# A change to a kernel

A Trainium2 kernel in Tile for eight cores. Each change is traced through the code before it is run; then its result is given, and at the end why.

## The inputs

From the reference program:

~~~python
D_MODEL = 1024
BATCH = 1
SEQ = 4096
DEPTH = 1
HEAD_DIM = 64
ATTN_WIDTH = D_MODEL // 2
N_ATTN_HEADS = ATTN_WIDTH // HEAD_DIM
SG_WIDTH = D_MODEL // 2
SG_GROUP_DIM = 64
N_SG_GROUPS = SG_WIDTH // SG_GROUP_DIM
SG_CHUNK = 128
MEM_WIDTH = D_MODEL // 2
N_MEM_HEADS = 4
MEM_HEAD_DIM = MEM_WIDTH // N_MEM_HEADS
N_MEM = 256
D_MIX = ATTN_WIDTH + SG_WIDTH + MEM_WIDTH
IN_WIDTHS = (ATTN_WIDTH, ATTN_WIDTH, ATTN_WIDTH, ATTN_WIDTH,
             2 * SG_WIDTH, SG_WIDTH,
             MEM_WIDTH, MEM_WIDTH)
IN_WIDTH = sum(IN_WIDTHS)
DILATED_CONFIGS = ((128, 1), (512, 4), (2048, 16))
BAND_BLOCK = 64
N_REL_BUCKETS = 32
REL_MAX_DISTANCE = 1024
EPS = 1e-6
NEG_BIG = -1e30
kernel_name = "hybrid_dilated_sgu_memory_layer"
_first_inputs = setup_float32
_narrow_inputs = setup_float32
~~~

The reference program's inputs, by name, type and shape, before any split over the cores:

~~~text
x: bfloat16 [1, 4096, 1024]
mem: bfloat16 [1, 256, 1024]
norm_g: bfloat16 [1, 1024]
mem_norm_g: bfloat16 [1, 1024]
w_in: bfloat16 [1, 1024, 4608]
sg_ln_g: bfloat16 [1, 512]
sg_ln_b: bfloat16 [1, 512]
sg_w: bfloat16 [1, 8, 128, 128]
sg_b: bfloat16 [1, 8, 128]
w_mem_kv: bfloat16 [1, 1024, 1024]
w_out: bfloat16 [1, 1536, 1024]
rel_bias: bfloat16 [32, 8]
final_norm_g: bfloat16 [1024]
~~~

## The kernel

This version passes the check below.

~~~python
import math
from contextlib import ExitStack
import ml_dtypes
import numpy as np
import concourse.bass as bass
from concourse import mybir
from concourse.libnrt import PhysicalAddress, get_dma_mask_from_physical, logical_to_physical_core_id
F32 = mybir.dt.float32
BF = mybir.dt.bfloat16
ACT = mybir.ActivationFunctionType
ALU = mybir.AluOpType
AX = mybir.AxisListType
BIG = 1.0e30
BRK = -1.0
GROUPS = [list(range(8))]
CFG = ((1, 1, 32), (4, 4, 8), (16, 16, 2))
def input_shard_spec():
    all8 = ("core_a", "core_b", "hbm")
    return {"rel_bias": (None, all8), "w_mem_kv": (None, None, all8)}
def _bucket(rel):
    half, max_exact = 16, 8
    ret = (rel > 0).astype(np.int32) * half
    n = np.abs(rel)
    large = max_exact + (np.log(np.maximum(n, 1).astype(np.float32) / max_exact)
                         / math.log(1024 / max_exact) * (half - max_exact)).astype(np.int32)
    large = np.minimum(large, half - 1)
    return (ret + np.where(n < max_exact, n, large)).astype(np.int32)
def _onehot():
    oh = np.zeros((32, 3 * 129), np.float32)
    rel = np.arange(129) - 64
    for c, (d, _, _) in enumerate(CFG):
        b = _bucket(rel * d)
        oh[b, c * 129 + np.arange(129)] = 1.0
    return oh
def kernel(tc, ins, outs):
    ET = mybir.EngineType
    with tc.manual_schedule(engines={ET.PE, ET.DVE, ET.Activation, ET.SP, ET.Pool}):
        _body(tc, ins, outs)
def send_rows(tc, ogs, prepare):
    nc = tc.nc
    full = list(ogs)
    with tc.collective(replica_groups=GROUPS, shared_outs=full, sems=len(ogs), alternate_barrier_sems=True) as cc:
        cc.wait_entry_barrier(synchronizes=full)
        ob = prepare()
        for part in range(len(ogs)):
            for arm in tc.SwitchCoreId([mybir.EngineType.Pool], n=512):
                base = arm.logical - arm.logical % 8
                def phys(r):
                    return logical_to_physical_core_id(base + r, arm.node_id_4, trn_type="TRN2")
                masks = [get_dma_mask_from_physical(phys(r), phys(0)) for r in range(8)]
                r = arm.logical % 8
                dst = PhysicalAddress.from_phys(phys(0))
                if part == 0:
                    w = 1024 // len(ogs)
                    for h in range(len(ogs)):
                        cc.remote_dma(ogs[h][:, r, :], ob[:, w * h:w * h + w], remote_sem=cc.sems[h], pid=dst.pnc,
                                      routing_id=arm.pa.rid, dma_engine_mask=masks[r])
                if r == 0:
                    cc.wait_inc(cc.sems[part], sum(bin(m).count("1") for m in masks), acquire=[full[part]])
def _body(tc, ins, outs):
    nc = tc.nc
    x, mem, w_in = ins["x"], ins["mem"], ins["w_in"]
    out = outs[0]
    with ExitStack() as st:
        E = st.enter_context
        cst = E(tc.tile_pool(name="cst", bufs=1))
        wp = E(tc.tile_pool(name="wp", bufs=5))
        wop = E(tc.tile_pool(name="wop", bufs=3))
        wk = E(tc.tile_pool(name="wk", bufs=2))
        w1 = E(tc.tile_pool(name="w1", bufs=1))
        wk3 = E(tc.tile_pool(name="wk3", bufs=2))
        wk4 = E(tc.tile_pool(name="wk4", bufs=4))
        pj = E(tc.tile_pool(name="pj", bufs=2, space=bass.MemoryType.PSUM))
        ps = E(tc.tile_pool(name="ps", bufs=3, space=bass.MemoryType.PSUM))
        wk8 = E(tc.tile_pool(name="wk8", bufs=7))
        pt = E(tc.tile_pool(name="pt", bufs=2, space=bass.MemoryType.PSUM))
        po = E(tc.tile_pool(name="po", bufs=1, space=bass.MemoryType.PSUM))
        dr = E(tc.tile_pool(name="dr", bufs=1, space=bass.MemoryType.DRAM))
        eye = nc.inline_tensor(np.eye(128, dtype=np.float32).astype(ml_dtypes.bfloat16))
        oh_d = nc.inline_tensor(_onehot().astype(ml_dtypes.bfloat16))
        ident = cst.tile([128, 128], BF, name="ident")
        nc.scalar.dma_start(out=ident[:], in_=eye[:])
        gT = cst.tile([128, 8], BF, name="gT")
        nc.scalar.dma_start(out=gT[:], in_=ins["norm_g"][0].rearrange("(k p) -> p k", p=128))
        oh = w1.tile([32, 387], BF, name="z")
        nc.scalar.dma_start(out=oh[:], in_=oh_d[:])
        rb = cst.tile([32, 1], BF, name="rb")
        nc.scalar.dma_start(out=rb[:], in_=ins["rel_bias"][:, :])
        mhalf = cst.tile([128, 4], F32, name="mhalf")
        nc.gpsimd.memset(mhalf[:], -0.5)
        pid = nc.sync.partition_id()
        xt = []
        for t in range(4):
            xx = cst.tile([128, 1024], BF, name=f"x{t}")
            nc.sync.dma_start(out=xx[:], in_=x[0, bass.ds(pid * 128 + 1024 * t, 128), :])
            xt.append(xx)
        def wload(c0):
            w = wp.tile([128, 8, 512], BF, name="w")
            nc.sync.dma_start(out=w[:], in_=w_in[0, :, c0:c0 + 512].rearrange("(k p) n -> p k n", p=128))
            return w
        wq = wload(0)
        wk_ = wload(512)
        wv = wload(1024)
        bB1 = wp.tile([128, 4096], BF, name="w")
        sv = bB1[:, 0:2048].rearrange("p (s t e) -> p s t e", s=8, t=4)
        memx = bB1[:, 2048:4096].rearrange("p (m d) -> p m d", m=2)
        sq = wop.tile([64, 8, 512], BF, name="wo")
        sk = wop.tile([64, 8, 512], BF, name="wo")
        bB2 = wop.tile([128, 4096], BF, name="wo")
        hmT = bB2[:, 0:2048].rearrange("p (k m) -> p k m", k=8)
        wm = bB2[:, 2048:3072].rearrange("p (k n) -> p k n", k=8)
        sgw = bB2[:, 3072:4096].rearrange("p (g q) -> p g q", g=8)
        mgT = cst.tile([128, 8], BF, name="mgT")
        nc.sync.dma_start(out=mgT[:], in_=ins["mem_norm_g"][0].rearrange("(k p) -> p k", p=128))
        nc.sync.dma_start(out=memx, in_=mem[0].rearrange("(m p) d -> p m d", p=128))
        nc.sync.dma_start(out=wm, in_=ins["w_mem_kv"][0].rearrange("(k p) n -> p k n", p=128))
        nc.sync.dma_start(out=sgw, in_=ins["sg_w"][0].rearrange("g p q -> p g q"))
        wvv = wload(2560)
        sgb = cst.tile([128, 8], BF, name="sgb")
        nc.sync.dma_start(out=sgb[:], in_=ins["sg_b"][0].rearrange("g p -> p g"))
        lng = cst.tile([128, 512], BF, name="lng")
        lnb = cst.tile([128, 512], BF, name="lnb")
        nc.sync.dma_start(out=lng[:], in_=ins["sg_ln_g"][0:1, :].to_broadcast([128, 512]))
        nc.sync.dma_start(out=lnb[:], in_=ins["sg_ln_b"][0:1, :].to_broadcast([128, 512]))
        def rstd_of(ssq, n, scale, name):
            v = wk.tile([128, n], F32, name=name + "v")
            nc.vector.tensor_scalar(v[:], ssq, scale, 1e-6, ALU.mult, ALU.add)
            r = wk.tile([128, n], F32, name=name + "r")
            nc.gpsimd.tensor_tensor(r[:], v[:], mhalf[:, 0:n], ALU.pow)
            return r
        hT = cst.tile([128, 8, 512], BF, name="hT")
        xr = []
        ssqs = []
        for t in range(4):
            junk = w1.tile([128, 1024], BF, name="junk")
            ssq = wk4.tile([128, 1], F32, name="ssq")
            nc.scalar.activation(junk[:], xt[t][:], ACT.Square, accum_out=ssq[:])
            ssqs.append(ssq)
        def x_rstd(t):
            v = wk4.tile([128, 1], F32, name="xrv")
            nc.vector.tensor_scalar(v[:], ssqs[t][:], 1.0 / 1024, 1e-6, ALU.mult, ALU.add)
            r = wk4.tile([128, 1], F32, name="xrr")
            nc.gpsimd.tensor_tensor(r[:], v[:], mhalf[:, 0:1], ALU.pow)
            xr.append(r)
        tps = {}
        def x_scale(t):
            xs = wk.tile([128, 1024], BF, name="xs")
            nc.vector.tensor_scalar(xs[:], xt[t][:], xr[t][:], None, ALU.mult)
            tp = pt.tile([128, 8, 128], BF, name="pt")
            for k in range(8):
                nc.tensor.transpose(tp[:, k, :], xs[:, 128 * k:128 * k + 128], ident[:])
            tps[t] = tp
        def x_out(t):
            nc.vector.tensor_tensor(hT[:, :, 128 * t:128 * t + 128], tps[t][:],
                                    gT[:].unsqueeze(2).to_broadcast([128, 8, 128]), ALU.mult)
        rbB = wk.tile([32, 128], BF, name="at")
        nc.vector.memset(rbB[:], -1.0)
        gy = cst.tile([128, 8, 512], BF, name="gy")
        vt = gy[:].rearrange("p a b -> p (a b)").bitcast(F32)[:, 0:1152].rearrange("p (c t) -> p c t", c=3)
        nc.gpsimd.memset(vt, BIG)
        V1 = cst.tile([128, 33, 1, 65], BF, name="V1")
        V4 = cst.tile([128, 9, 4, 65], BF, name="V4")
        V16 = cst.tile([128, 3, 16, 65], BF, name="V16")
        Vs = (V1, V4, V16)
        vm = cst.tile([128, 2, 4, 129], BF, name="vm")
        pL = [cst.tile([128, 4, 256], BF, name=f"pL{i}") for i in range(2)]
        def pool_init():
            for V in Vs:
                nc.gpsimd.memset(V[:, :, :, 64:65], 2.0)
                nc.gpsimd.memset(V[0:64, 0, :, 0:64], 0.0)
            for V, m in ((V1, 32), (V4, 8), (V16, 2)):
                nc.gpsimd.memset(V[64:128, m, :, :], 0.0)
            nc.gpsimd.memset(vm[:, :, :, 128:129], 2.0)
            for p in pL:
                nc.gpsimd.memset(p[:, :, 0:64], 0.0)
        x_rstd(0)
        x_rstd(1)
        x_scale(0)
        x_rstd(2)
        x_scale(1)
        x_out(0)
        x_rstd(3)
        x_scale(2)
        x_out(1)
        x_scale(3)
        x_out(2)
        x_out(3)
        pool_init()
        nc.vector.tensor_scalar(rbB[:], rbB[:], rb[:], None, ALU.mult)
        acc = ps.tile([128, 512], F32, name="S")
        nc.tensor.matmul(acc[:, 0:387], rbB[:], oh[:], start=True, stop=True)
        nc.vector.tensor_copy(vt[:, :, 0:129], acc[:, 0:387].rearrange("p (c t) -> p c t", c=3))
        vtd = dr.tile([128 * 1152], F32, name="vtd")
        nc.sync.dma_start(out=vtd[:].rearrange("(p f) -> p f", p=128), in_=vt.rearrange("p c t -> p (c t)"))
        Bt = cst.tile([128, 3, 256], F32, name="Bt")
        for c in range(3):
            a = vtd[384 * c:384 * c + 127 * 1151 + 256]
            src = bass.AP(tensor=a.tensor, offset=a.offset, ap=[[1151, 128], [1, 256]])
            nc.sync.dma_start(out=Bt[:, c, :], in_=src)
        QK2 = cst.tile([128, 2, 4, 8, 128], BF, name="QKT")
        nc.gpsimd.memset(QK2[64:128], 0.0)
        QKT = QK2[0:64]
        V_d = dr.tile([4096, 64], BF, name="V_d")
        mssq = wk.tile([128, 2], F32, name="mssq")
        mxs = {}
        def m_scale(m):
            xs = wk.tile([128, 1024], BF, name="xs")
            nc.vector.tensor_scalar(xs[:], memx[:, m, :], mr[:, m:m + 1], None, ALU.mult)
            mxs[m] = xs
        def m_out(m):
            tp = pt.tile([128, 8, 128], BF, name="pt")
            for k in range(8):
                nc.tensor.transpose(tp[:, k, :], mxs[m][:, 128 * k:128 * k + 128], ident[:])
            nc.vector.tensor_tensor(hmT[:, :, 128 * m:128 * m + 128], tp[:],
                                    mgT[:].unsqueeze(2).to_broadcast([128, 8, 128]), ALU.mult)
        sgT = bB1[:, 2048:3072].rearrange("p (g q) -> p g q", g=8)
        for a, w in ((0, wq), (1, wk_)):
            for b in range(4):
                if a == 1 and b == 0:
                    for m in range(2):
                        junk = w1.tile([128, 1024], BF, name="junk")
                        nc.scalar.activation(junk[:], memx[:, m, :], ACT.Square, accum_out=mssq[:, m:m + 1])
                    mr = rstd_of(mssq[:], 2, 1.0 / 1024, "mr")
                if a == 1 and 1 <= b <= 2:
                    m_scale(b - 1)
                if a == 1 and b >= 2:
                    m_out(b - 2)
                acc = pj.tile([128, 512], F32, name="pj")
                for k in range(8):
                    nc.tensor.matmul(acc[:], w[:, k, 128 * b:128 * b + 128], hT[:, k, :], start=(k == 0), stop=(k == 7))
                sc = -0.125 if a == 0 else 1.0
                nc.scalar.mul((sq, sk)[a][:, 2 * b, :], acc[0:64, :], sc)
                nc.vector.tensor_scalar((sq, sk)[a][:, 2 * b + 1, :], acc[64:128, :], sc, None, ALU.mult)
        with tc.collective(replica_groups=GROUPS, shared_outs=[QKT], sems=1) as cc:
            inc = 0
            for a, src in ((0, sq), (1, sk)):
                inc += cc.remote_dma_broadcast_einops(
                    QKT[:, a], src[:].rearrange("e s (t i) -> e s t i", t=4),
                    remote_sem=cc.sems[0], rearrange="R e S t i -> S e t R i")
            cc.wait_inc(cc.sems[0], inc, acquire=[QKT])
        QTf = QK2[:, 0].rearrange("e t r i -> e (t r i)")
        KTf = QK2[:, 1].rearrange("e t r i -> e (t r i)")
        for t in range(4):
            acc = pj.tile([128, 512], F32, name="pj")
            for k in range(8):
                nc.tensor.matmul(acc[:], hT[:, k, 128 * t:128 * t + 128], wv[:, k, :], start=(k == 0), stop=(k == 7))
            if t == 1:
                tp = pt.tile([128, 8, 128], BF, name="pt")
                for g in range(8):
                    nc.tensor.transpose(tp[:, g, :], sgw[:, g, :], ident[:])
                nc.vector.tensor_copy(sgT, tp[:])
            eng = nc.scalar.copy if t % 2 else nc.vector.tensor_copy
            eng(sv[:, :, t, :], acc[:].rearrange("p (s e) -> p s e", s=8))
        with tc.collective(replica_groups=GROUPS, shared_outs=[V_d[:]], sems=1) as cc:
            inc = cc.remote_dma_broadcast_einops(
                V_d[:].rearrange("(t r p) e -> t r p e", t=4, r=8), sv,
                remote_sem=cc.sems[0], rearrange="R p S t e -> S t R p e")
            cc.wait_inc(cc.sems[0], inc, acquire=[V_d[:]])
        acc = pj.tile([128, 512], F32, name="pj")
        for k in range(8):
            nc.tensor.matmul(acc[:, 0:256], wm[:, k, :], hmT[:, k, :], start=(k == 0), stop=(k == 7))
        kvs = wk.tile([128, 256], BF, name="at")
        nc.scalar.copy(kvs[:], acc[:, 0:256])
        kvT = cst.tile([128, 8, 256], BF, name="kvT")
        with tc.collective(replica_groups=GROUPS, shared_outs=[kvT[:]], sems=1) as cc:
            inc = cc.remote_dma_broadcast_einops(kvT[:], kvs[:], remote_sem=cc.sems[0], repeat="R p m -> S p R m")
            cc.wait_inc(cc.sems[0], inc, acquire=[kvT[:]])
        def proj_half(w, t, acc, half):
            for k in range(4 * half, 4 * half + 4):
                nc.tensor.matmul(acc[:], hT[:, k, 128 * t:128 * t + 128], w[:, k, :], start=(k == 0), stop=(k == 7))
        def proj(w, t):
            acc = pj.tile([128, 512], F32, name="pj")
            proj_half(w, t, acc, 0)
            proj_half(w, t, acc, 1)
            return acc
        ya = [cst.tile([128, 8, 64], BF, name=f"ya{t}") for t in range(4)]
        ym = [gy[:, t, :] for t in range(4)]
        ys = [cst.tile([128, 512], BF, name=f"ys{t}") for t in range(4)]
        ga = [gy[:, 4 + t, :] for t in range(4)]
        wu = wload(2048)
        def mixing(t, vh, u):
            acc = pj.tile([128, 512], F32, name="pj")
            for g in range(8):
                nc.tensor.matmul(acc[:, 64 * g:64 * g + 64], sgT[:, g, :], vh[:, 64 * g:64 * g + 64], start=True, stop=True)
            mx = wk.tile([128, 8, 64], F32, name="tf")
            nc.vector.tensor_tensor(mx[:], acc[:].rearrange("p (g e) -> p g e", g=8), sgb[:].unsqueeze(2).to_broadcast([128, 8, 64]), ALU.add)
            nc.vector.scalar_tensor_tensor(ys[t][:], mx[:].rearrange("p g e -> p (g e)"), 0.5, u[:], ALU.mult, ALU.mult)
        def vv_unit(t):
            vv = wk.tile([128, 512], BF, name="yg")
            nc.scalar.activation(vv[:], proj(wvv, t)[:], ACT.Gelu_apprx_tanh)
            bs = wk.tile([128, 6], F32, name="bs")
            nc.vector.bn_stats(bs[:], vv[:])
            mv = wk.tile([128, 2], F32, name="mv")
            nc.vector.bn_aggr(mv[:], bs[:])
            r = rstd_of(mv[:, 1:2], 1, 1.0, "lr")
            vh = wk.tile([128, 512], BF, name="mpT")
            nc.vector.tensor_scalar(vh[:], vv[:], mv[:, 0:1], r[:], ALU.subtract, ALU.mult)
            nc.vector.tensor_tensor(vh[:], vh[:], lng[:], ALU.mult)
            nc.vector.tensor_tensor(vh[:], vh[:], lnb[:], ALU.add)
            return vh
        def u_unit(t):
            u = wk.tile([128, 512], BF, name="mp")
            nc.scalar.activation(u[:], proj(wu, t)[:], ACT.Gelu_apprx_tanh)
            return u
        vh0 = vv_unit(0)
        vh1 = vv_unit(1)
        wqm = wload(3584)
        wgm = wload(4096)
        for q, (m, p0) in enumerate(((0, 64), (1, 0), (1, 64), (2, 0))):
            nc.sync.dma_start(out=V16[p0:p0 + 64, m, :, 0:64], in_=V_d[1024 * q:1024 * q + 1024].rearrange("(p r) e -> p r e", r=16))
        v4 = V_d[:].rearrange("(m h p r) e -> h r p m e", m=8, h=2, r=4)
        for r4 in range(4):
            nc.sync.dma_start(out=V4[64:128, 0:8, r4, 0:64], in_=v4[0, r4])
            nc.sync.dma_start(out=V4[0:64, 1:9, r4, 0:64], in_=v4[1, r4])
        v1 = V_d[:].rearrange("(m h p) e -> h p m e", h=2, p=64)
        nc.sync.dma_start(out=V1[64:128, 0:32, 0, 0:64], in_=v1[0])
        nc.sync.dma_start(out=V1[0:64, 1:33, 0, 0:64], in_=v1[1])
        u = u_unit(0)
        mixing(0, vh0, u)
        vh2 = vv_unit(2)
        u = u_unit(1)
        mixing(1, vh1, u)
        vh3 = vv_unit(3)
        u = u_unit(2)
        mixing(2, vh2, u)
        u3 = u_unit(3)
        qmT = cst.tile([128, 4, 512], BF, name="qmT")
        def gate_unit(w, t, dst, mul=False):
            acc = pj.tile([128, 512], F32, name="pj")
            proj_half(w, t, acc, 0)
            yield 1.05
            proj_half(w, t, acc, 1)
            th = wk.tile([128, 512], F32, name="tf")
            nc.scalar.activation(th[:], acc[:], ACT.Tanh, scale=0.5)
            yield 1.05
            if mul:
                gb = wk.tile([128, 512], BF, name="yg")
                nc.vector.scalar_tensor_tensor(gb[:], th[:], 1.0, acc[:], ALU.add, ALU.mult)
                nc.gpsimd.tensor_tensor(dst[:], gb[:], dst[:], ALU.mult)
            else:
                nc.vector.scalar_tensor_tensor(dst[:], th[:], 1.0, acc[:], ALU.add, ALU.mult)
            gated.add(id(dst))
        gated = set()
        def qm_unit(h):
            acc = pj.tile([128, 512], F32, name="pj")
            for k in range(8):
                nc.tensor.matmul(acc[:], wqm[:, k, 128 * h:128 * h + 128], hT[:, k, :], start=(k == 0), stop=(k == 7))
                if k == 3:
                    yield 1.05
            nc.scalar.mul(qmT[:, h, :], acc[:], -(128.0 ** -0.5))
            yield 1.05
        def mem_kv_unit():
            tp = pt.tile([128, 8, 128], BF, name="pt")
            for h in range(4):
                for m in range(2):
                    nc.tensor.transpose(tp[:, 4 * m + h, :], kvT[:, 4 + h, 128 * m:128 * m + 128], ident[:])
            for m in range(2):
                nc.vector.tensor_copy(vm[:, m, :, 0:128], tp[:, 4 * m:4 * m + 4, :])
            yield 0.6
        mem_p, mem_pT = {}, {}
        def mem_S(u):
            t, h2 = u // 2, u % 2
            S = ps.tile([128, 2, 256], F32, name="S")
            for hh in range(2):
                h = 2 * h2 + hh
                nc.tensor.matmul(S[:, hh, :], qmT[:, h, 128 * t:128 * t + 128], kvT[:, h, :], start=True, stop=True)
            mt = wk.tile([128, 2], F32, name="mmt")
            nc.vector.tensor_reduce(mt[:], S[:], AX.X, ALU.min)
            p = wk.tile([128, 2, 256], BF, name="mp")
            for hh in range(2):
                nc.scalar.activation(p[:, hh, :], S[:, hh, :], ACT.Exp, bias=mt[:, hh:hh + 1], scale=-1.0)
            mem_p[u] = p
        def mem_T(u):
            p = mem_p.pop(u)
            T = pt.tile([128, 4, 128], BF, name="pt")
            for hh in range(2):
                for m in range(2):
                    nc.tensor.transpose(T[:, 2 * hh + m, :], p[:, hh, 128 * m:128 * m + 128], ident[:])
            pT = wk.tile([128, 4, 128], BF, name="mpT")
            nc.scalar.copy(pT[:], T[:])
            mem_pT[u] = pT
        def mem_O(u):
            t, h2 = u // 2, u % 2
            pT = mem_pT.pop(u)
            o = po.tile([128, 2, 129], F32, name="o")
            for hh in range(2):
                h = 2 * h2 + hh
                for m in range(2):
                    nc.tensor.matmul(o[:, hh, :], pT[:, 2 * hh + m, :], vm[:, m, h, :], start=(m == 0), stop=(m == 1))
            assert id(ym[t]) in gated
            rl = wk.tile([128, 2], F32, name="rl")
            nc.vector.reciprocal(rl[:], o[:, :, 128])
            for hh in range(2):
                h = 2 * h2 + hh
                sl = ym[t][:, 128 * h:128 * h + 128]
                nc.vector.scalar_tensor_tensor(sl, o[:, hh, 0:128], rl[:, hh:hh + 1], sl, ALU.mult, ALU.mult)
        wo = []
        def wo_load(k3):
            w = wop.tile([128, 4, 1024], BF, name="wo")
            nc.sync.dma_start(out=w[:], in_=ins["w_out"][0, 512 * k3:512 * k3 + 512, :].rearrange("(k p) n -> p k n", p=128))
            wo.append(w)
        def filler():
            mixing(3, vh3, u3)
            yield 0.3
            wgs = wload(3072)
            wga = wload(1536)
            for k3 in range(3):
                wo_load(k3)
            yield from qm_unit(0)
            yield from mem_kv_unit()
            for h in range(1, 4):
                yield from qm_unit(h)
            for t in range(3):
                yield from gate_unit(wgm, t, ym[t])
                yield from gate_unit(wgs, t, ys[t], mul=True)
                if t == 0:
                    yield from gate_unit(wga, 0, ga[0])
            yield from gate_unit(wgm, 3, ym[3])
            while 0 not in merged or merged[0] > now[0] - 2:
                yield None
            yield from gateB(0)
            yield from trA(0)
            yield from trB(0)
            accs[0] = [pj.tile([128, 512], F32, name="pj")[:] for _ in range(2)]
            for n in range(2):
                for k in range(12):
                    nc.tensor.matmul(accs[0][n], yTs[0][:, k, :], wo[k // 4][:, k % 4, 512 * n:512 * n + 512], start=(k == 0), stop=(k == 11))
                    if k % 4 == 3:
                        yield 1.05
                        if k == 11:
                            z_add(0, n)
            yield BRK
            yield from norm(0)
            yield from gate_unit(wgs, 3, ys[3], mul=True)
            scale(0)
            yield BRK
            yield from gate_unit(wga, 1, ga[1])
            apply(0)
            yield BRK
            for t in range(2, 4):
                yield from gate_unit(wga, t, ga[t])
            while 1 not in merged or merged[1] > now[0] - 2:
                yield None
            yield from gateB(1)
            yield from trA(1)
            yield from trB(1)
            yield from mmA(1)
            yield from mmB(1)
        mem_at = {}
        w = {}
        yTs, accs, ygs, zs, obs = {}, {}, {}, {}, {}
        def trA(t):
            yT = wk.tile([128, 12, 128], BF, name="yT")
            yTs[t] = yT
            for b, src in ((1, ys[t]), (2, ym[t])):
                tp = pt.tile([128, 4, 128], BF, name="pt")
                for k in range(4):
                    nc.tensor.transpose(tp[:, k, :], src[:, 128 * k:128 * k + 128], ident[:])
                nc.scalar.copy(yT[:, 4 * b:4 * b + 4, :], tp[:])
                yield 0.3
            yield BRK
        def mmA(t):
            if t % 2:
                accs[t] = [pj.tile([128, 512], F32, name="pj")[:] for _ in range(2)]
            else:
                accs[t] = [ps.tile([128, 2, 256], F32, name="S")[:].rearrange("p a b -> p (a b)") for _ in range(2)]
            for n in range(2):
                for k in range(4, 12):
                    nc.tensor.matmul(accs[t][n], yTs[t][:, k, :], wo[k // 4][:, k % 4, 512 * n:512 * n + 512], start=(k == 4), stop=False)
                    if k == 7:
                        yield 1.05
                yield 1.05
        def gateB(t):
            yg = wk.tile([128, 512], BF, name="yg")
            nc.vector.tensor_tensor(yg[:], ya[t][:].rearrange("p r e -> p (r e)"), ga[t][:], ALU.mult)
            ygs[t] = yg
            yield BRK
        def trB(t):
            tp = pt.tile([128, 4, 128], BF, name="pt")
            for k in range(4):
                nc.tensor.transpose(tp[:, k, :], ygs[t][:, 128 * k:128 * k + 128], ident[:])
            nc.scalar.copy(yTs[t][:, 0:4, :], tp[:])
            yield 0.3
            yield BRK
        def mmB(t):
            yT, acc = yTs[t], accs[t]
            for n in range(2):
                sl = slice(512 * n, 512 * n + 512)
                for k in range(4):
                    nc.tensor.matmul(acc[n], yT[:, k, :], wo[0][:, k, sl], start=False, stop=(k == 3))
                yield 1.05
                z_add(t, n)
        def z_add(t, n):
            if n == 0:
                if t % 2:
                    z = hT[:, 0:4, :].rearrange("p a b -> p (a b)").bitcast(F32)
                else:
                    z = w1.tile([128, 1024], F32, name="z")[:]
                zs[t] = (z, wk4.tile([128, 2], F32, name="ssq2"))
            sl = slice(512 * n, 512 * n + 512)
            nc.vector.tensor_tensor(zs[t][0][:, sl], accs[t][n], xt[t][:, sl], ALU.add)
        def norm(t):
            z, ssq = zs[t]
            junk = w1.tile([128, 1024], BF, name="junk")
            for n in range(2):
                sl = slice(512 * n, 512 * n + 512)
                nc.scalar.activation(junk[:, sl], z[:, sl], ACT.Square, scale=1.0 / 32, accum_out=ssq[:, n:n + 1])
            yield BRK
        def scale(t):
            z, ssq = zs[t]
            v = wk.tile([128, 1], F32, name="frv")
            nc.vector.scalar_tensor_tensor(v[:], ssq[:, 0:1], 1e-6, ssq[:, 1:2], ALU.add, ALU.add)
            r = wk.tile([128, 1], F32, name="frr")
            nc.gpsimd.tensor_tensor(r[:], v[:], mhalf[:, 0:1], ALU.pow)
            obs[t] = (wk.tile([128, 1024], BF, name="xs"), r)
        def apply(t):
            ob, r = obs[t]
            z, ssq = zs[t]
            w = 256 if t == 3 else 512
            for n in range(1024 // w):
                sl = slice(w * n, w * n + w)
                nc.vector.scalar_tensor_tensor(ob[:, sl], z[:, sl], r[:], fg[:, sl], ALU.mult, ALU.mult)
        def send(t):
            ogs = [wp.tile([128, 8, 512], BF, name="w")[:] for _ in range(2)]
            np_ = 2
            if t == 3:
                np_ = 4
                ogs = [o.rearrange("p r c -> p (r c)").rearrange("p (h r c) -> p h r c", h=2, r=8)[:, h] for o in ogs for h in range(2)]
            w = 1024 // np_
            if t < 3:
                send_rows(tc, ogs, lambda: obs[t][0])
            else:
                def prepare():
                    scale(3)
                    apply(3)
                    return obs[3][0]
                send_rows(tc, ogs, prepare)
            def store():
                with tc.If(pid == 0):
                    for n in range(np_):
                        nc.sync.dma_start(out=out[0, 1024 * t:1024 * t + 1024, w * n:w * n + w].rearrange("(r p) c -> p r c", p=128), in_=ogs[n])
            events.setdefault(now[0] + 3, []).append(store)
        OD = dr.tile([2, 4096, 34], F32, name="OD")
        Ls = {}
        nl = [0]
        def att_S(c, tiles):
            d, R, NM = CFG[c]
            kind = [(64 if n == 0 else 0, 192 if n == NM - 1 else 256) for r, n in tiles]
            if c == 0:
                t, j0 = tiles[0][1] // 8, tiles[0][1] % 8
                if j0 == 0:
                    Ls[t] = wk.tile([128, 3, 8, 34], F32, name="L")
                os_ = Ls[t][:, 0, j0:j0 + 4, :]
            else:
                os_ = wk8.tile([128, 4, 34], F32, name="os")[:]
            mt = os_[:, :, 33]
            if all(k[0] for k in kind) or all(k[1] == 192 for k in kind):
                p = pL[nl[0] % 2]
                nl[0] += 1
            else:
                p = wk3.tile([128, 4, 256], BF, name="p")
                if kind[0][0]:
                    nc.gpsimd.memset(p[:, 0, 0:64], 0.0)
                if kind[3][1] == 192:
                    nc.gpsimd.memset(p[:, 3, 192:256], 0.0)
            Ss = []
            for h in range(2):
                S = ps.tile([128, 2, 256], F32, name="S")
                Ss.append(S)
                for ii in range(2):
                    r, n = tiles[2 * h + ii]
                    lo, hi = kind[2 * h + ii]
                    q0 = r + d * 128 * n
                    k0 = r + d * (128 * n - 64 + lo)
                    nk = hi - lo
                    nc.tensor.matmul(S[:, ii, lo:hi], QTf[:, q0:q0 + 127 * d + 1:d], KTf[:, k0:k0 + (nk - 1) * d + 1:d], start=True, stop=True)
            for h in range(2):
                s2 = wk4.tile([128, 2, 256], F32, name="s2")
                for ii in range(2):
                    i = 2 * h + ii
                    lo, hi = kind[i]
                    nc.vector.tensor_tensor_reduce(s2[:, ii, lo:hi], Ss[h][:, ii, lo:hi], Bt[:, c, lo:hi], 1.0, 3.0e38, ALU.add, ALU.min, mt[:, i:i + 1])
                    nc.scalar.activation(p[:, i, lo:hi], s2[:, ii, lo:hi], ACT.Exp, bias=mt[:, i:i + 1], scale=-1.0)
            return c, tiles, kind, os_, p
        def att_T(stt):
            c, tiles, kind, os_, p = stt
            T = pt.tile([128, 4, 2, 128], BF, name="pt")
            pT = wk3.tile([128, 4, 2, 128], BF, name="pT")
            for i in range(4):
                lo, hi = kind[i]
                nc.tensor.transpose(T[:, i, 0, :], p[:, i, 0:128], ident[:])
                nc.tensor.transpose(T[:, i, 1, :], p[:, i, 128:256], ident[:])
            nc.vector.tensor_copy(pT[:], T[:])
            return c, tiles, kind, os_, pT
        def att_O(stt):
            c, tiles, kind, os_, pT = stt
            d, R, NM = CFG[c]
            V = Vs[c]
            o = po.tile([128, 4, 65], F32, name="o")
            for i, (r, n) in enumerate(tiles):
                nc.tensor.matmul(o[:, i, :], pT[:, i, 0, :], V[:, n, r, :], start=True, stop=False)
                nc.tensor.matmul(o[:, i, :], pT[:, i, 1, :], V[:, n + 1, r, :], start=False, stop=True)
            nc.scalar.copy(os_[:, :, 0:32].bitcast(BF), o[:, :, 0:64])
            nc.scalar.copy(os_[:, :, 32:33], o[:, :, 64:65])
            if d > 1:
                r0, n0 = tiles[0]
                base = d * 128 * n0
                dst = OD[c - 1, base:base + 128 * d, :].rearrange("(p r) e -> p r e", r=d)[:, r0:r0 + 4, :]
                nc.sync.dma_start(out=dst, in_=os_)
        def merge_load(t):
            for c in (2, 1):
                nc.sync.dma_start(out=Ls[t][:, c], in_=OD[c - 1, 1024 * t:1024 * t + 1024].rearrange("(j p) e -> p j e", p=128))
        def merge(t):
            L = Ls.pop(t)
            lv, tv = L[:, :, :, 32], L[:, :, :, 33]
            ve = nc.vector if t >= 2 else nc.gpsimd
            M = wk.tile([128, 8], F32, name="M")
            nc.vector.tensor_reduce(M[:], tv.rearrange("p c j -> p j c"), AX.X, ALU.min)
            f = wk.tile([128, 3, 8], F32, name="f")
            ve.tensor_tensor(f[:], M[:].unsqueeze(1).to_broadcast([128, 3, 8]), tv, ALU.subtract)
            nc.scalar.activation(f[:], f[:], ACT.Exp)
            yield
            fl = wk.tile([128, 3, 8], F32, name="fl")
            ve.tensor_tensor(fl[:], f[:], lv, ALU.mult)
            ls = wk.tile([128, 8], F32, name="ls")
            ve.tensor_tensor(ls[:], fl[:, 0], fl[:, 1], ALU.add)
            ve.tensor_tensor(ls[:], ls[:], fl[:, 2], ALU.add)
            yield
            nc.vector.reciprocal(ls[:], ls[:])
            ve.tensor_tensor(f[:], f[:], ls[:].unsqueeze(1).to_broadcast([128, 3, 8]), ALU.mult)
            fo = w1.tile([128, 3, 8, 64], BF, name="fo")
            at = wk.tile([128, 8, 64], BF, name="at")
            ve.tensor_tensor(fo[:], L[:, :, :, 0:32].bitcast(BF), f[:].unsqueeze(3).to_broadcast([128, 3, 8, 64]), ALU.mult)
            ve.tensor_tensor(fo[:, 0], fo[:, 0], fo[:, 1], ALU.add)
            ve.tensor_tensor(at[:], fo[:, 0], fo[:, 2], ALU.add)
            with tc.collective(replica_groups=GROUPS, shared_outs=[ya[t][:]], sems=1) as cc:
                inc = cc.remote_dma_broadcast_einops(ya[t][:], at[:], remote_sem=cc.sems[0], rearrange="R p S e -> S p R e")
                cc.wait_inc(cc.sems[0], inc, acquire=[ya[t][:]])
        sched = []
        for t in range(4):
            if t % 2 == 0:
                sched += [(2, [(4 * g + i, t // 2) for i in range(4)], None) for g in range(4)]
            sched += [(1, [(i, 2 * t + g) for i in range(4)], (t, g - 2)) for g in range(2)]
            sched += [(0, [(0, 8 * t + 4 * g + i) for i in range(4)], (t, g)) for g in range(2)]
        fg = cst.tile([128, 1024], BF, name="fg")
        nc.sync.dma_start(out=fg[:], in_=ins["final_norm_g"][:].unsqueeze(0).to_broadcast([128, 1024]))
        merged = {}
        now = [0]
        fill = filler()
        credit = [0.0]
        def run_fill(budget, tail=False):
            credit[0] += budget
            while credit[0] > 0:
                c = next(fill, None)
                if c == BRK:
                    if not tail:
                        break
                    continue
                if c is None:
                    credit[0] = min(credit[0], 0.0)
                    break
                credit[0] -= c
        def right_edges():
            for p in pL:
                nc.gpsimd.memset(p[:, :, 192:256], 0.0)
        events = {8: [right_edges]}
        pend_T = pend_O = None
        n = len(sched)
        PER = 1.8
        def after_O(i, mg):
            if mg is None:
                return
            t, g = mg
            if g == -1:
                merge_load(t)
            elif g == 1 and t < 3:
                def mm():
                    m = merge(t)
                    next(m)
                    yield
                    next(m)
                    yield
                    for _ in m:
                        pass
                    merged[t] = now[0]
                m = mm()
                for k in range(1, 4):
                    events.setdefault(i + k, []).append(lambda: next(m, None))
        for i in range(n):
            now[0] = i
            c, tiles, mg = sched[i]
            cur = att_S(c, tiles) + (mg,)
            for ev in events.pop(i, ()):
                ev()
            run_fill(PER / 2)
            nxt = None
            if i - 3 in mem_at:
                mem_O(mem_at[i - 3])
            u = len(mem_at)
            if u < 8 and id(ym[u // 2]) in gated and i - 1 not in mem_at:
                mem_at[i] = u
                mem_S(mem_at[i])
            if pend_T is not None:
                nxt = att_T(pend_T[:5]) + (pend_T[5],)
            if i - 1 in mem_at:
                mem_T(mem_at[i - 1])
            run_fill(PER / 2)
            if pend_O is not None:
                att_O(pend_O[:5])
                after_O(i, pend_O[5])
            pend_O, pend_T = nxt, cur
        def flush(i):
            for k in sorted(events):
                if k <= i:
                    for ev in events.pop(k):
                        ev()
        def run(*gens):
            for g in gens:
                for _ in g:
                    pass
        now[0] = n
        run_fill(0.6, True)
        last = att_T(pend_T[:5])
        run_fill(0.6, True)
        att_O(pend_O[:5])
        after_O(n, pend_O[5])
        run_fill(0.8, True)
        att_O(last)
        for _ in fill:
            pass
        assert len(mem_at) == 8
        for i in range(n, n + 3):
            if i - 3 in mem_at:
                mem_O(mem_at[i - 3])
            if i - 1 in mem_at:
                mem_T(mem_at[i - 1])
        flush(n + 2)
        m3 = merge(3)
        run(m3, gateB(2), trA(2), norm(1))
        scale(1)
        apply(1)
        send(0)
        run(mmA(2))
        send(1)
        flush(n + 3)
        run(trB(2), mmB(2), norm(2), gateB(3), trA(3))
        scale(2)
        apply(2)
        send(2)
        run(mmA(3), trB(3), mmB(3), norm(3))
        send(3)
        flush(n + 100)
~~~

## The check

Each version is built for the chip and then run in the instruction-level simulator with its race detector on. The run must end, and the outputs must be finite and agree with the reference within bounds. A version can fail by a data race, a semaphore race, a deadlock, NaN or inf, wrong values, a read of memory that it has not written, or a refusal by the build. The simulator fills memory that was never written with NaN and refuses most reads of bytes that still belong to an earlier tile. Tile gives a tile its slot at its first write; tiles of one tag take their slots in the order in which the code first writes them, while other ready work may be reordered; a deadlock over slots is found when the kernel is built. The race detector takes semaphore waits and drains, with what follows from them, as order. Queue order serves between TensorE's matmuls and transposes, except in the row-tile case below; on another engine it does not order a compute instruction's write after an earlier compute instruction's read, whatever the distance. It also counts as data races, when nothing orders them, two engines on one PSUM bank and 32-partition quadrant, reads included; two matmuls from different row tiles of one tiling mode into one bank and quadrant; and two Pool instructions in which different Q7 cores both read or both write the same 16 partitions, the cores being counted from each operand's start partition. A wait on an engine's compute instruction covers its earlier compute instructions. Most reads of SBUF or PSUM bytes last written under another tensor's name are refused, padding included.

## Change 1, to the kernel above

~~~diff
--- before.py
+++ after.py
@@ -82,6 +82,8 @@
         nc.scalar.dma_start(out=ident[:], in_=eye[:])
         gT = cst.tile([128, 8], BF, name="gT")
         nc.scalar.dma_start(out=gT[:], in_=ins["norm_g"][0].rearrange("(k p) -> p k", p=128))
+        gF = cst.tile([128, 8], F32, name="gF")
+        nc.vector.tensor_copy(gF[:], gT[:])
         oh = w1.tile([32, 387], BF, name="z")
         nc.scalar.dma_start(out=oh[:], in_=oh_d[:])
         rb = cst.tile([32, 1], BF, name="rb")
@@ -132,9 +134,12 @@
         xr = []
         ssqs = []
         for t in range(4):
-            junk = w1.tile([128, 1024], BF, name="junk")
+            junk = wk.tile([128, 1024], BF, name="xs") if t == 1 else w1.tile([128, 1024], BF, name="junk")
             ssq = wk4.tile([128, 1], F32, name="ssq")
-            nc.scalar.activation(junk[:], xt[t][:], ACT.Square, accum_out=ssq[:])
+            if t == 1:
+                nc.vector.tensor_tensor_reduce(junk[:], xt[t][:], xt[t][:], 1.0, 0.0, ALU.mult, ALU.add, ssq[:])
+            else:
+                nc.scalar.activation(junk[:], xt[t][:], ACT.Square, accum_out=ssq[:])
             ssqs.append(ssq)
         def x_rstd(t):
             v = wk4.tile([128, 1], F32, name="xrv")
@@ -151,8 +156,11 @@
                 nc.tensor.transpose(tp[:, k, :], xs[:, 128 * k:128 * k + 128], ident[:])
             tps[t] = tp
         def x_out(t):
-            nc.vector.tensor_tensor(hT[:, :, 128 * t:128 * t + 128], tps[t][:],
-                                    gT[:].unsqueeze(2).to_broadcast([128, 8, 128]), ALU.mult)
+            kd = (8, 6, 5, 4)[t]
+            nc.vector.tensor_tensor(hT[:, 0:kd, 128 * t:128 * t + 128], tps[t][:, 0:kd, :],
+                                    gT[:, 0:kd].unsqueeze(2).to_broadcast([128, kd, 128]), ALU.mult)
+            for k in range(kd, 8):
+                nc.scalar.mul(hT[:, k, 128 * t:128 * t + 128], tps[t][:, k, :], gF[:, k:k + 1])
         rbB = wk.tile([32, 128], BF, name="at")
         nc.vector.memset(rbB[:], -1.0)
         gy = cst.tile([128, 8, 512], BF, name="gy")
@@ -256,6 +264,8 @@
                 V_d[:].rearrange("(t r p) e -> t r p e", t=4, r=8), sv,
                 remote_sem=cc.sems[0], rearrange="R p S t e -> S t R p e")
             cc.wait_inc(cc.sems[0], inc, acquire=[V_d[:]])
+        warm = wk.tile([128, 4], F32, name="mmt")
+        nc.scalar.activation(warm[:], mhalf[:], ACT.Gelu_apprx_tanh)
         acc = pj.tile([128, 512], F32, name="pj")
         for k in range(8):
             nc.tensor.matmul(acc[:, 0:256], wm[:, k, :], hmT[:, k, :], start=(k == 0), stop=(k == 7))
@@ -269,7 +279,7 @@
             for k in range(4 * half, 4 * half + 4):
                 nc.tensor.matmul(acc[:], hT[:, k, 128 * t:128 * t + 128], w[:, k, :], start=(k == 0), stop=(k == 7))
         def proj(w, t):
-            acc = pj.tile([128, 512], F32, name="pj")
+            acc = ps.tile([128, 512], F32, name="S")
             proj_half(w, t, acc, 0)
             proj_half(w, t, acc, 1)
             return acc
@@ -364,8 +374,8 @@
             for hh in range(2):
                 h = 2 * h2 + hh
                 nc.tensor.matmul(S[:, hh, :], qmT[:, h, 128 * t:128 * t + 128], kvT[:, h, :], start=True, stop=True)
-            mt = wk.tile([128, 2], F32, name="mmt")
-            nc.vector.tensor_reduce(mt[:], S[:], AX.X, ALU.min)
+            mt = wk.tile([128, 4], F32, name="mmt")
+            nc.vector.tensor_reduce(mt[:, 0:2], S[:], AX.X, ALU.min)
             p = wk.tile([128, 2, 256], BF, name="mp")
             for hh in range(2):
                 nc.scalar.activation(p[:, hh, :], S[:, hh, :], ACT.Exp, bias=mt[:, hh:hh + 1], scale=-1.0)
@@ -412,39 +422,35 @@
                 yield from qm_unit(h)
             for t in range(3):
                 yield from gate_unit(wgm, t, ym[t])
-                yield from gate_unit(wgs, t, ys[t], mul=True)
+                if t < 2:
+                    yield from gate_unit(wgs, t, ys[t], mul=True)
                 if t == 0:
                     yield from gate_unit(wga, 0, ga[0])
-            yield from gate_unit(wgm, 3, ym[3])
+            yield from trA(0)
+            yield from mmA(0, pj)
             while 0 not in merged or merged[0] > now[0] - 2:
                 yield None
             yield from gateB(0)
-            yield from trA(0)
             yield from trB(0)
-            accs[0] = [pj.tile([128, 512], F32, name="pj")[:] for _ in range(2)]
-            for n in range(2):
-                for k in range(12):
-                    nc.tensor.matmul(accs[0][n], yTs[0][:, k, :], wo[k // 4][:, k % 4, 512 * n:512 * n + 512], start=(k == 0), stop=(k == 11))
-                    if k % 4 == 3:
-                        yield 1.05
-                        if k == 11:
-                            z_add(0, n)
+            yield from mmB(0)
             yield BRK
             yield from norm(0)
-            yield from gate_unit(wgs, 3, ys[3], mul=True)
+            yield from gate_unit(wgm, 3, ym[3])
             scale(0)
             yield BRK
-            yield from gate_unit(wga, 1, ga[1])
+            yield from gate_unit(wgs, 2, ys[2], mul=True)
             apply(0)
             yield BRK
-            for t in range(2, 4):
+            send(0)
+            yield from gate_unit(wgs, 3, ys[3], mul=True)
+            for t in range(1, 4):
                 yield from gate_unit(wga, t, ga[t])
             while 1 not in merged or merged[1] > now[0] - 2:
                 yield None
             yield from gateB(1)
             yield from trA(1)
             yield from trB(1)
-            yield from mmA(1)
+            yield from mmA(1, pj)
             yield from mmB(1)
         mem_at = {}
         w = {}
@@ -459,8 +465,8 @@
                 nc.scalar.copy(yT[:, 4 * b:4 * b + 4, :], tp[:])
                 yield 0.3
             yield BRK
-        def mmA(t):
-            if t % 2:
+        def mmA(t, pool):
+            if pool is pj:
                 accs[t] = [pj.tile([128, 512], F32, name="pj")[:] for _ in range(2)]
             else:
                 accs[t] = [ps.tile([128, 2, 256], F32, name="S")[:].rearrange("p a b -> p (a b)") for _ in range(2)]
@@ -539,7 +545,7 @@
                 with tc.If(pid == 0):
                     for n in range(np_):
                         nc.sync.dma_start(out=out[0, 1024 * t:1024 * t + 1024, w * n:w * n + w].rearrange("(r p) c -> p r c", p=128), in_=ogs[n])
-            events.setdefault(now[0] + 3, []).append(store)
+            events.setdefault(now[0] + 2, []).append(store)
         OD = dr.tile([2, 4096, 34], F32, name="OD")
         Ls = {}
         nl = [0]
@@ -613,7 +619,7 @@
         def merge(t):
             L = Ls.pop(t)
             lv, tv = L[:, :, :, 32], L[:, :, :, 33]
-            ve = nc.vector if t >= 2 else nc.gpsimd
+            ve = nc.vector if t == 3 else nc.gpsimd
             M = wk.tile([128, 8], F32, name="M")
             nc.vector.tensor_reduce(M[:], tv.rearrange("p c j -> p j c"), AX.X, ALU.min)
             f = wk.tile([128, 3, 8], F32, name="f")
@@ -718,35 +724,42 @@
             for g in gens:
                 for _ in g:
                     pass
-        now[0] = n
-        run_fill(0.6, True)
-        last = att_T(pend_T[:5])
-        run_fill(0.6, True)
-        att_O(pend_O[:5])
-        after_O(n, pend_O[5])
-        run_fill(0.8, True)
-        att_O(last)
-        for _ in fill:
-            pass
-        assert len(mem_at) == 8
-        for i in range(n, n + 3):
+        def late_mem(i):
             if i - 3 in mem_at:
                 mem_O(mem_at[i - 3])
             if i - 1 in mem_at:
                 mem_T(mem_at[i - 1])
+        assert len(mem_at) == 8
+        now[0] = n
+        run_fill(1.0, True)
+        late_mem(n)
+        last = att_T(pend_T[:5])
+        run_fill(1.0, True)
+        att_O(pend_O[:5])
+        after_O(n, pend_O[5])
+        flush(n)
+        run_fill(1.6, True)
+        late_mem(n + 1)
+        att_O(last)
+        m3 = merge(3)
+        next(m3)
+        now[0] = n + 4
+        run_fill(2.0, True)
+        late_mem(n + 2)
+        run(trA(2), m3, fill)
         flush(n + 2)
-        m3 = merge(3)
-        run(m3, gateB(2), trA(2), norm(1))
+        run(norm(1), gateB(2))
         scale(1)
         apply(1)
-        send(0)
-        run(mmA(2))
+        run(mmA(2, ps))
         send(1)
-        flush(n + 3)
-        run(trB(2), mmB(2), norm(2), gateB(3), trA(3))
+        run(trB(2), mmB(2), norm(2), trA(3))
+        flush(n + 6)
         scale(2)
         apply(2)
+        run(gateB(3))
         send(2)
-        run(mmA(3), trB(3), mmB(3), norm(3))
+        run(mmA(3, pj), trB(3), mmB(3), norm(3))
+        flush(n + 6)
         send(3)
         flush(n + 100)
~~~

### Trace

1. The hunks in order.
 - `gF`: new cst tile, F32, filled by DVE from `gT`.
 - Square sum for t=1: moves to DVE, scratch in wk tag "xs".
 - `x_out`: split between DVE and ScalarE over one `pt` bank.
 - `warm`: a Gelu into tag "mmt"; `mem_S` takes `mt` as [128,4].
 - `proj`: PSUM tag "pj" becomes "S".
 - Filler: `trA(0)`/`mmA(0, pj)` come before the merge wait, the gates are reordered, and `send(0)` moves inside.
 - `mmA` takes a pool; the store event is at +2; merge(2) runs on Pool.
 - Tail: new order, `late_mem`, flushes, and the assert earlier.

2. `gF` is fully written by `tensor_copy(gF[:], gT[:])` after the DMA of `gT`. Each `nc.scalar.mul(..., gF[:, k:k+1])` reads a [128,1] fp32 pointer, and the Trainium skill lists scale as a possible [128,1] operand. The input is bf16 PSUM, legal at element alignment, and the output is SBUF.

3. Can DVE and ScalarE collide on `tps[t]`? The tile is 8×128×2 = 2048 bytes, one bank, and the two engines read disjoint columns. The Trainium skill's PSUM page makes even read against read a collision. Tile orders any same-bank pair of two engines within a tensor, so the reads are serialized. kd = 8, 6, 5, 4 plus `range(kd, 8)` covers every k once.

4. `tensor_tensor_reduce(junk, xt, xt, 1.0, 0.0, mult, add, ssq)` has the argument order used in `att_S`. Both inputs start at partition 0 and the accumulator is F32. The bf16 elementwise output resembles the Square scratch, though a builder check on it is not printed: a small residual risk. "xs" has two slots; scratch is first, then x_scale(0) and (1), and the scratch frees after its own write.

5. `warm` reads `mhalf`, set over all four columns. `mt[:, 0:2]` is written, and only columns 0 and 1 are read. No stale read.

6. Space, in bytes per partition with 32-byte rounding: cst 86400 including gF, wp 40960, wop 24576, wk 2×15136 = 30272, w1 9216, wk3 8192, wk4 8704, wk8 3808. The total is 212128 against about 212,800, so about 700 remain. "mmt" at 16 bytes still rounds to 32. PSUM stays 2+3+2+1 = 8 banks.

7. `proj` on "S": each accumulator is 2 KiB and is released by its Gelu, before `att_S` starts. `mixing` stays on pj. No cycle.

8. Does `trA(0)` read `ym[0]` before both `mem_O` calls have multiplied it? The merge wait used to cover this, so it needs numbers. Call m has cumulative budget 0.9m, with m = 2i+1 and 2i+2. Spent: 0.3, two 1.05, 0.6, six 1.05 gives 9.3. wgm0 runs to 11.4, wgs0 to 13.5, wga0 to 15.6, wgm1 to 17.7, wgs1 to 19.8, wgm2 to 21.9. `gated.add` for ym[0] comes at 11.4, so m=13, the first half of i=6. Then `mem_at[6]=0`, `mem_at[8]=1`, `mem_O(0)` at i=9 and `mem_O(1)` at i=11. The `ym[0]` transposes come at 22.2, m=25, the first half of i=12. That is after i=11, by one iteration, so Tile sees the right write first.

9. `mmA(0, pj)` starts at 22.5, in call 26 or 27 depending on rounding, and reaches 26.7 either way. It holds both pj slots; until `z_add` nothing else asks for pj, since the attention and `mem_S` use "S". merge(0) is called at i=10, 11, 12, so merged[0]=12. The wait is tested at m=30, i=14: `12 > 12` is false, and gateB(0) follows.

10. After that: trB(0) at i=15 first half, mmB(0) at i=15 second half, its last `z_add` at i=16, norm(0) at i=16 second half. `start=(k == 4)` opens each bank, then k=0..3 with stop at 3: twelve terms, one start.

11. Does the earlier `assert len(mem_at) == 8` hold? wgm3 is emitted in call 35, i=17 first half, with credit 2.4, so ym[3] is gated there. ym[1] is gated in call 20 (i=9) and ym[2] at i=12. `mem_S` units therefore fall at 6, 8, 10, 12, 14, 16, 18, 20: eight. The last `mem_O` is at i=23, so `late_mem` has nothing left. The assert holds.

12. wgs2 costs 33.3, and apply(0) lands in call 37 or 38. `send(0)` is at i=18 or 19, its store at 20 or 21, inside the loop. Slots of "w": the last five tiles are wu, wqm, wgm, wgs, wga; wu, wqm and wgm have finished, so two receive tiles fit while wgs and wga live. Sends 1 to 3 need six more: three come from wgm, wgs, wga, the rest from send 0 and send 1, whose stores are emitted before send(3). send(1)'s store at 30 is flushed before send(2).

13. Can the mid-loop send deadlock? On core 0 Pool waits in `wait_inc`, and SP may then wait at the `tc.If` store. The remote cores need only the entry barrier, which core 0 has already joined, and their own earlier work. Every core has the same collective order: merge 0, 1, send 0, merge 2, 3, sends 1 to 3. The internals of `alternate_barrier_sems` are not printed; nothing shown makes this interleaving reuse a semaphore.

14. merge(2) on Pool uses the operations merges 0 and 1 already use: SBUF only, all operands at partition 0. Its third part is event 24, run by `flush(n)`, before gateB(2). `merge_load(3)` is at i=23, and `next(m3)` follows `att_O(last)`.

15. Tail: wga3 ends at 41.7, i=23, and gateB(1) follows with merged[1]=16. trA(1) comes after `mem_O` at 13 and 15; trA(2) after 17 and 19. `run(trA(2), m3, fill)` exhausts the filler, so both z_add(1) halves precede norm(1). "yT": trA(2) reuses tile 0's slot, trA(3) tile 1's after mmB(1). `accs[3]` on pj follows the release of `accs[1]`. z(1) in hT is written after every gate has read hT; z(3) overwrites it after apply(1). gateB(3) follows m3's collective.

16. No failing place remains. The riskiest new access is the read of `ym[0]` in the early `trA(0)`; it is closed by `if i - 3 in mem_at: mem_O(...)` at i=11 against the transposes at i=12. Unseen builder checks and collective barriers leave some doubt. The forecast is a pass.

Verdict before the run: it passes the check (chance of passing: 77 in 100).

### Result

The version passed the check.

## Why change 1 passed

A near version deadlocked:

~~~text
concourse.bass_interp.DeadlockException: Deadlock detected!
Tile z_185 (needed by I-187, InstCustomDveAnt from kernel.py::140) is waiting for a slot of tag 'z' (without tag= or offset=, a tile's tag is its name) of pool 'w1' (bufs=1); all of that tag's slots are held by z_142.
If the tiles on a line above must be live at the same time, raise bufs= for their tag or give some of them another tag.
Core 0, ins I-190, InstActivation from kernel.py::142 deadlocked waiting for instruction I-187, InstCustomDveAnt from kernel.py::140 to start in instruction I-190
[cut]
~~~

From that version to this one:

~~~diff
--- before.py
+++ after.py
@@ -135,5 +135,5 @@
         ssqs = []
         for t in range(4):
-            junk = w1.tile([128, 1024], BF, name="z" if t == 1 else "junk")
+            junk = wk.tile([128, 1024], BF, name="xs") if t == 1 else w1.tile([128, 1024], BF, name="junk")
             ssq = wk4.tile([128, 1], F32, name="ssq")
             if t == 1:
~~~

The easiest place to break was the scratch of the t=1 square sum, moved to DVE by `nc.vector.tensor_tensor_reduce(junk[:], xt[t][:], xt[t][:], ...)`. In the near version that scratch took `name="z"` in `w1`, which has `bufs=1`. The one slot of "z" was already held by `oh = w1.tile([32, 387], BF, name="z")`, filled by DMA early and last read by `nc.tensor.matmul(acc[:, 0:387], rbB[:], oh[:], ...)`.

That matmul comes after `x_rstd(1)`, `x_scale(1)` and the rest of the x work in the code. On DVE, the `rbB` multiply that feeds it also comes after them. So the scratch waits for `oh` to be released, while the work that precedes the release needs the `ssq` that the scratch's instruction writes. The message agrees: z_185 waits for the slot held by z_142, which is `oh`, the only tile of that tag written before the scratch; the stuck ScalarE activation is likely the next trip's Square.

Here the scratch is `wk.tile([128, 1024], BF, name="xs")`. "xs" has two slots, nothing is written there earlier, and the scratch is read by nobody, so its slot frees after its own write. `x_scale(0)` takes the other slot and `x_scale(1)` the freed one. The deciding rule, from the check's text and the message: when all slots of its tag are held, a tile waits at its first write until one is released; under `tc.manual_schedule`, as here, that wait deadlocks if the release needs a later instruction on the same engine.

On a chip. No chip run of this version is shown, and a pass in the simulator leaves that open.

The trace in hindsight. The forecast was right. Step 4 decided the spot the near version shows: two "xs" slots, scratch freed after its own write. The run also settles its doubt about the bf16 scratch output.

Step 13 is false in "on core 0 Pool waits in `wait_inc`": by default `wait_inc` executes nothing and holds no engine; core 0's later reads of `full[part]`, the stores, wait for the count. Its conclusion stands.

Step 12's slot count holds: wgm's last unit, `gate_unit(wgm, 3, ym[3])`, is emitted before `send(0)`, so wu, wqm and wgm have no later reader there, and the two receive tiles need only two of those three slots.

Steps 13 and 16 rested on unprinted barrier internals.

To carry over. When scratch is given an existing tag in a Tile kernel, list that tag's slots and who holds them at the scratch's first write, and check that the holder's last reader does not come behind work that needs the scratch's instruction.
